# A change to a kernel

A Trainium2 kernel in Tile. Each change is traced through the code before it is run; then its result is given, and at the end why.

## The inputs

From the reference program:

~~~python
D_MODEL = 1024
BATCH = 1
SEQ = 512
DEPTH = 2
CHUNK = 64
N_MIXERS = 2
HEAD_SIZE = 64
N_HEADS = D_MODEL // HEAD_SIZE
D_FF = 4 * D_MODEL
CONV_WIDTH = 3
D_DECAY_LORA = 64
D_AAA_LORA = 64
D_MV_LORA = 32
D_GATE_LORA = 160
N_CONV_LAYERS = (DEPTH + 1) // 2
N_RWKV_LAYERS = DEPTH // 2
N_VRES = max(N_RWKV_LAYERS - 1, 0)
N_MOD = 6
NORM_EPS = 1e-6
GN_EPS = 64e-5
N_A_LAYERS = DEPTH // 2
N_B_LAYERS = DEPTH - N_A_LAYERS
GDN_HEADS = 8
GDN_DK = 128
GDN_DV = 128
GDN_KDIM = GDN_HEADS * GDN_DK
GDN_VDIM = GDN_HEADS * GDN_DV
QKV_DIM = 2 * GDN_KDIM + GDN_VDIM
GDN_PROJ_DIM = QKV_DIM + GDN_VDIM + 2 * GDN_HEADS
CONV_WIDTH_2 = 4
SB_HEADS = 8
SB_DH = D_MODEL // SB_HEADS
SB_DIM = SB_HEADS * SB_DH
Q_BLOCK = 128
D_FF_2 = -(-8 * D_MODEL // (3 * 256)) * 256
EPS = 1e-6
_drawn_inputs = setup_inputs
def setup_inputs(seed=0):
    out = dict(first_inputs(seed))
    for name, value in second_inputs(seed + 1).items():
        if name != "x":
            out[name + "_2"] = value
    return out
def setup_inputs(seed=0):
    import zlib
    import numpy as np
    out = dict(_drawn_inputs(seed))
    spreads = {}
    factors = {'rw_w1': 8.0,
     'rw_w2': 8.0,
     'rw_a0': 7.363,
     'rw_a1': 7.137,
     'rw_a2': 7.176,
     'rw_k_k': 2.97,
     'rw_ln_w': 7.011,
     'rw_ln_b': 8.0,
     'attn_norm_2': 5.245,
     'ffn_norm_2': 5.213,
     'gdn_o_gain_2': 8.0,
     'kv_norm_2': 24.507,
     'k_gain_2': 24.186,
     'sb_q_gain_2': 23.656}
    for name, (base, spread) in spreads.items():
        noise = np.random.default_rng([zlib.crc32(name.encode()), seed]).standard_normal(out[name].shape)
        drawn = base * np.exp(spread * noise) if base else spread * noise
        out[name] = __import__('jax').numpy.asarray(drawn.astype(out[name].dtype))
    for name, factor in factors.items():
        out[name] = (out[name] * factor).astype(out[name].dtype)
    return out
~~~

## The kernel

This version passes the check below. Parts that the changes do not touch are left out, as marked.

~~~python
from contextlib import ExitStack
import numpy as np
import concourse.bass as bass
import concourse.tile as tile
from concourse import mybir
from concourse._compat import with_exitstack
F32 = mybir.dt.float32
F32R = mybir.dt.float32r
AF = mybir.ActivationFunctionType
ALU = mybir.AluOpType
P = 128
S = 512
D = 1024
KD = 8
# ... lines 15 to 33 left out
VEC = {n: i * KD for i, n in enumerate(_vec_names())}
NVEC = len(VEC) * KD
VEC_OG = NVEC
VEC_KG = NVEC + 1
VEC_QG = NVEC + 2
NVEC += 3
CST = {}
_c = 0
# ... lines 42 to 48 stand in the diff
NCST = _c
def _consts():
    c = np.zeros((P, NCST), np.float32)
    i = np.arange(P)
    def put(n, a):
        o, w = CST[n]
        c[:, o:o + w] = a
    blk = (i[:, None] // 64) == (i[None, :] // 64)
    put("ident", np.eye(P))
    put("bd1", blk)
    put("hsel", blk[:, ::64])
    put("bdc", np.eye(P) - blk / 64.0)
    put("bdm", blk / 64.0)
    put("strict_bd", blk & (i[:, None] < i[None, :]))
    put("incl_st", (i[:, None] % 64) <= i[None, :64])
    put("addm", np.where(i[None, :] >= i[:, None], 0.0, NEG))
# ... lines 65 to 74 stand in the diff
    kt = k // P
    return np.ascontiguousarray(w.reshape(kt, P, m // bc, bc).transpose(2, 1, 0, 3)).reshape(m // bc, P, kt * bc)
def _cols(*ws, width=P):
    n = ws[0].shape[1] // width
    return np.concatenate([w[:, j * width:(j + 1) * width] for j in range(n) for w in ws], axis=1)
def _feat(v):
    return np.asarray(v).reshape(KD, P).T
def layout(I):
    I = {k: np.asarray(v) for k, v in I.items()}
    A = {}
    A["x"] = np.ascontiguousarray(I["x"][0].T.reshape(KD, P, S).transpose(1, 0, 2))
    vec = np.zeros((P, NVEC), np.float32)
    def put(n, v):
        vec[:, VEC[n]:VEC[n] + KD] = _feat(v)
# ... lines 89 to 126 left out
        sl = slice(m * P, (m + 1) * P)
# ... lines 128 to 154 left out
NRAW = 4
NSPL = 2
PSB = {"mm": 2, "pA": 2, "pB": 2, "pC": 1, "pO": 1}
class Ctx:
    pass
class Kern:
    def __init__(self, ctx, tc, A, out):
        self.ctx, self.tc, self.nc, self.A, self.out = ctx, tc, tc.nc, A, out
        self.const = ctx.enter_context(tc.tile_pool(name="const", bufs=1))
        self.wp = ctx.enter_context(tc.tile_pool(name="wp", bufs=3))
        self.pp = ctx.enter_context(tc.tile_pool(name="pp", bufs=1, space=bass.MemoryType.PSUM))
# ... lines 166 to 179 left out
    def C(self, n):
        if n in self.fill:
            return self.fill[n][:, :]
        o, w = CST[n]
        return self.cst[:, o:o + w]
    def V(self, n, k=None):
        o = VEC[n]
        return self.vec[:, o:o + KD] if k is None else self.vec[:, o + k:o + k + 1]
    def phase(self, name):
        st = ExitStack()
        self.tmp = st.enter_context(self.tc.tile_pool(name="t" + name, bufs=2))
        return st
    def t(self, pool, tag, shape=(P, S), dt=F32, bufs=None):
        if tag in ("c0", "c1", "c2"):
            bufs = 1
        return pool.tile(list(shape), dt, tag=tag, name=tag, bufs=bufs)
    def ps(self, tag):
        return self.pp.tile([P, S], F32, tag=tag, name=tag, bufs=PSB[tag])
    def psa(self, tag="pA"):
        return self.ps("pA")
    def psm(self):
        return self.ps("mm")
    def wstream(self, src, kt=KD):
        nc = self.nc
        for ap in src:
            raw = self.t(self.wp, "raw", (P, KD, P), F32, NRAW)
            rv = raw[:, :kt, :]
            nc.sync.dma_start(rv, ap.rearrange("p (k c) -> p k c", k=kt))
            yield self.wsplit(rv, kt)
    def wsplit(self, rv, kt=KD, n=P):
        hi = self.t(self.wp, "whi", (P, KD, P), F32R, NSPL)[:, :kt, :n]
        lo = self.t(self.wp, "wlo", (P, KD, P), F32R, NSPL)[:, :kt, :n]
        self.split(rv, hi, lo)
        return hi, lo
    def mm(self, w, ahi, alo, ps=None, kt=KD, start=True, stop=True, msz=P):
        nc = self.nc
        hi, lo = w
# ... lines 217 to 227 left out
        ps = [self.psm(), self.psm()]
# ... lines 229 to 234 left out
    def tiles(self, ws, n, ahi, alo):
        for p in self.mm2(ws, ahi, alo):
            yield p
        for _ in range(n - 2):
            yield self.mm(next(ws), ahi, alo)
    def pmul(self, out, a, b, op=ALU.mult):
        self.nc.gpsimd.tensor_tensor(out, a, b, op)
# ... lines 242 to 245 left out
        hi = [self.t(pool, f"{tag}h{k}", (P, S), F32R, bufs) for k in range(n)]
        lo = [self.t(pool, f"{tag}l{k}", (P, S), F32R, bufs) for k in range(n)]
# ... lines 248 to 252 left out
        self.last_act = nc.scalar.activation(e, c, AF.Silu)
# ... lines 254 to 258 left out
        for kk in range(2):
# ... lines 260 to 268 left out
        ps = self.psa("adaps")
# ... lines 270 to 274 left out
        for _ in range(n):
# ... lines 276 to 286 left out
    def rstd(self, ps, eps, out=None, scale=-0.5, tag="t1"):
        nc = self.nc
        l = self.t(self.tmp, tag)
        nc.scalar.activation(l, ps, AF.Ln, bias=self.C(eps))
        r = out if out is not None else self.t(self.tmp, "t2" if tag == "t1" else "c2")
        nc.scalar.activation(r, l, AF.Exp, scale=scale)
        return r
# ... lines 294 to 296 left out
        nc.scalar.activation(t, r, AF.Square, scale=float(np.sqrt(0.5)))
        nc.vector.scalar_tensor_tensor(t, ps, eps, t, ALU.add, ALU.mult)
        nc.vector.scalar_tensor_tensor(r, t, 1.5, r, ALU.subtract, ALU.mult, reverse0=True)
        return r
    def norm_rstd(self, out=None):
        ps = self.psa("normps")
# ... lines 303 to 307 left out
        sh, sc = self.mod[i][3 * j], self.mod[i][3 * j + 1]
        G = self.t(self.tmp, "G", (P, KD))
        nc.vector.scalar_tensor_tensor(G, sc, 1.0, self.V(f"norm_g{i}{j}"), ALU.add, ALU.mult)
        hi, lo = (None, None) if keep is not None else self.acts(pool, tag)
# ... lines 312 to 321 left out
        hi, lo = self.acts(pool, tag)
# ... lines 323 to 326 left out
    def add_x(self, ps, m, gate=None, last=None):
# ... lines 328 to 335 left out
        nc, A = self.nc, self.A
# ... lines 337 to 370 left out
        ws = self.tiles(self.wstream([self.A[name][b] for b in range(8)]), 8, yh, yl)
# ... lines 372 to 374 left out
    def out_proj2(self, name, pool, tag, Y, gate=None):
        src = self.A[name]
# ... lines 377 to 383 left out
        raw = self.t(self.wp, "raw", (P, KD, P), F32, NRAW)
        self.nc.sync.dma_start(raw, src[:, :, n * P:].rearrange("b p c -> p b c"))
        hi, lo = self.wsplit(raw)
# ... lines 387 to 391 left out
        nc, A = self.nc, self.A
# ... lines 393 to 419 left out
            down(3, prev)
    def table(self, after=None, name="natural_log_exp_and_others"):
        if after is None:
            self.nc.scalar.preload_act_table_set(name)
# ... lines 424 to 499 stand in the diff
                self.rwkv_proj(pool, scr, mr, nrm)
            yk = outer.enter_context(tc.tile_pool(name="ry", bufs=1))
            Y = [self.t(yk, f"y{k}") for k in range(KD)]
            with self.phase("rb"), tc.tile_pool(name="rb", bufs=1) as pool:
                self.table(self.last_act)
                omk = self.t(pool, "omk", (P, KD))
                nc.vector.tensor_scalar(omk, self.V("k_a"), -1.0, 1.0, ALU.mult, ALU.add)
                one65 = self.t(pool, "one65", (P, 8, 65))
# ... lines 508 to 522 stand in the diff
    def rwkv_proj(self, pool, scr, mr, nrm):
        nc, A = self.nc, self.A
        tt, stt, ts = nc.vector.tensor_tensor, nc.vector.scalar_tensor_tensor, nc.vector.tensor_scalar
        act = nc.scalar.activation
        def T(tag, shape=(P, S), bufs=1):
            return self.t(pool, tag, shape, F32, bufs)
        rr = self.norm_rstd()
        sh, scl = self.mod[1][0], self.mod[1][1]
        G = self.t(self.tmp, "G", (P, KD))
# ... lines 532 to 549 left out
        def lora(j, c0, ns, ps, start=True, stop=True):
# ... lines 551 to 570 left out
        def kout(m, ps):
# ... lines 572 to 574 left out
            sq = self.t(self.tmp, "t0")
            act(sq, t, AF.Square, scale=self.V("k_k", m))
            pk = self.psa()
            for c in range(4):
                nc.tensor.matmul(pk[:, 2 * c:2 * c + 2], sq[:, c * P:(c + 1) * P], self.C("hsel"), start=True, stop=True)
            ts(nrm[:, m, :], pk[:, 0:8], 1e-24, None, ALU.max)
        def w2(m, c0):
            raw = self.t(self.wp, "raw", (P, KD, P), F32, NRAW).rearrange("p k c -> p (k c)")[:, :256]
            nc.sync.dma_start(raw, A["l2"][m][:, c0:c0 + 256])
# ... lines 584 to 589 stand in the diff
                ps = self.psa("lo2")
# ... lines 591 to 597 stand in the diff
            ps = self.psa("lo2")
            for q, (a, b) in enumerate(((wh, Tg[0]), (wh, Tg[1]), (wl, Tg[0]))):
                nc.tensor.matmul(ps, a[:, 0:P], b, start=q == 0, stop=False)
            nc.vector.tensor_copy(wh[64:96, P:], wl[64:96, P:].bitcast(F32))
            nc.tensor.matmul(ps, wh[0:96, P:], Tg2[0:96, :], start=False, stop=True)
            t = self.t(self.tmp, "t2")
# ... lines 604 to 606 left out
        ws = self.tiles(self.wstream(wk), 8, *mr)
        for m in range(2):
            kout(m, next(ws))
        pw = self.ps("pB")
        lora(1, 0, (P,), (pw,), stop=False)
        kout(2, next(ws))
        lora(4, P, (P,), (pw,), start=False)
        kout(3, next(ws))
        Tw, Ta = small(AF.Tanh, pw[0:64, :]), small(AF.Copy, pw[64:P, :])
        pg, pg2 = self.ps("pB"), self.ps("pC")
# ... lines 617 to 625 left out
        nc.scalar.copy(Tg2[0:32, :], t[0:32, :])
        nc.scalar.copy(Tg2[64:96, :], t[0:32, :])
        tt(Tg2[32:64, :], t[0:32, :], Tg2[0:32, :].bitcast(F32), ALU.subtract)
        mix(3, mv)
        for m in range(5, 8):
            lora2(2 * m - 10)
            lora2(2 * m - 9)
# ... lines 633 to 639 stand in the diff
        for m in range(KD):
            t = self.t(self.tmp, "t2")
# ... lines 642 to 791 stand in the diff
                                                                   space=bass.MemoryType.DRAM) as dp:
            rb = self.t(pool, "rfin")
            self.norm_rstd(rb)
            fa = self.t(pool, "fa", (P, KD))
            nc.vector.tensor_tensor(fa, self.V("final_g"), self.V("attn_norm0"), ALU.mult)
            ah, al = self.gained(pool, lambda k: fa[:, k:k + 1], "a")
# ... lines 798 to 800 left out
            r12 = self.t(pool, "r12")
# ... lines 802 to 813 left out
                nc.tensor.matmul(pt[:, c * 16:(c + 1) * 16], ab[:, c * P:(c + 1) * P], self.C("ident")[:16, :16],
                                 start=True, stop=True)
# ... lines 816 to 827 left out
            pt = self.psa("gt")
# ... lines 829 to 831 left out
            ngc = self.t(pool, "ngc", (P, 4, 8))
            gc = pt[:, 0:32].rearrange("p (c h) -> p c h", c=4)
            nc.scalar.activation(ngc, gc, AF.Copy, scale=-1.0)
            kdc = self.t(pool, "kdc", (P, 4, 8))
            nc.vector.tensor_tensor(kdc, pt[:, 32:64].rearrange("p (c h) -> p c h", c=4), ngc, ALU.add)
            nc.scalar.activation(kdc, kdc, AF.Exp)
            pr = self.psa("gr")
            for c in range(4):
                nc.tensor.matmul(pr[0:8, c * P:(c + 1) * P], g[:, c, :], self.C("tri_incl"), start=True, stop=True)
            gcr = self.t(pool, "gcr", (8, S))
            nc.scalar.copy(gcr, pr[0:8, :])
            ber = self.t(pool, "ber", (8, S))
            self.sigmoid(ber, ab[0:8, :])
            rows = dp.tile([2, 8, S], F32, name="rows")
            nc.sync.dma_start(rows[0], gcr)
# ... lines 847 to 859 stand in the diff
        e = self.t(pool, tag, shape)
        nc.scalar.activation(e, z, AF.Abs)
        nc.scalar.activation(e, e, AF.Exp, scale=-1.0)
        nc.scalar.activation(e, e, AF.Ln, bias=self.C("one"))
        nc.vector.scalar_tensor_tensor(out, z, 0.0, e, ALU.max, ALU.add)
        return e
    def sigmoid(self, e, c, eng=None):
        nc = self.nc
        n = e.shape[0]
        (eng or nc.gpsimd).tensor_scalar(e, c, -40.0, None, ALU.max)
        nc.scalar.activation(e, e, AF.Exp, scale=-1.0)
        nc.scalar.activation(e, e, AF.Ln, bias=self.C("one")[:n])
        nc.scalar.activation(e, e, AF.Exp, scale=-1.0)
    def silu(self, pool, c):
# ... lines 874 to 880 stand in the diff
            return self.t(pool, tag, shape, F32, bufs)
        def v3(a):
            return a.rearrange("p (c t) -> p c t", c=4)
        gcb, beb = T("gcb"), T("beb")
        nc.sync.dma_start(gcb, rows[0, hd:hd + 1, :].to_broadcast([P, S]))
        nc.sync.dma_start(beb, rows[1, hd:hd + 1, :].to_broadcast([P, S]))
# ... lines 887 to 890 left out
        for c in range(4):
            nc.scalar.activation(Dm[:, c * P:(c + 1) * P], gcb[:, c * P:(c + 1) * P], AF.Exp,
                                 bias=ngc[:, c, hd:hd + 1])
        s = {}
        for t in "qkv":
# ... lines 896 to 904 left out
            if t != "v":
# ... lines 906 to 909 left out
                rr = self.rstd(pn, "eps6")
                stt(c, c, 128.0 ** -0.5 if t == "q" else 1.0, rr, ALU.mult, ALU.mult)
        ps = self.mm(next(ws), ah, al)
# ... lines 913 to 918 left out
        LT, At = T("LT"), T("At", bufs=2)
        pk, pq = self.psa("pk"), self.psa("pq")
        for c in range(4):
            sl = slice(c * P, (c + 1) * P)
            nc.tensor.matmul(pk[:, sl], k[:, sl], kb[:, sl], start=True, stop=True)
            nc.tensor.matmul(pq[:, sl], k[:, sl], q[:, sl], start=True, stop=True)
        tt(At, pq, Dm, ALU.mult)
        tt(v3(Dm), v3(Dm), self.C("strict")[:, None, :].to_broadcast([P, 4, P]), ALU.mult)
        stt(LT, pk, -1.0, Dm, ALU.mult, ALU.mult)
        pk, pv = self.psa("pkt"), self.psa("pvt")
# ... lines 929 to 936 stand in the diff
            nc.scalar.activation(bv[:, sl], pv[:, sl], AF.Copy, scale=beta[:, c, hd:hd + 1])
# ... lines 938 to 944 stand in the diff
            sl = slice(c * P, (c + 1) * P)
            pp = self.ps("pC")
            pr, pu, pS = pp[:, 0:P], pp[:, P:2 * P], pp[:, 2 * P:3 * P]
            if c > 0:
                nc.tensor.matmul(pr, ke[:, sl], Sst, start=True, stop=True)
                rhs = T("rhs", (P, P), 2)
                tt(rhs, bv[:, sl], pr, ALU.subtract)
# ... lines 952 to 954 left out
            U = T("U", (P, P), 2)
            nc.scalar.copy(U, pu)
            if c < 3:
                nc.tensor.matmul(pS, kd[:, sl], U, start=True, stop=True)
                Sn = T("S", (P, P), 2)
# ... lines 960 to 970 left out
        sq = self.t(self.tmp, "c1")
        nc.scalar.activation(sq, o, AF.Square)
        pn = self.ps("pC")
        nc.tensor.matmul(pn, self.C("ones128"), sq, start=True, stop=True)
        rr = self.rstd(pn, "eps6", tag="c1")
        tt(o, o, rr, ALU.mult)
        stt(o, o, self.vec[:, VEC_OG:VEC_OG + 1], z, ALU.mult, ALU.mult)
    def ffn(self, i, last=False):
        nc, A = self.nc, self.A
# ... lines 980 to 1019 left out
        nc, A, tc = self.nc, self.A, self.tc
# ... lines 1021 to 1035 left out
    def sb_head(self, pool, h, ws, ka, qa, rb, qg, O):
        nc = self.nc
        tt, stt = nc.vector.tensor_tensor, nc.vector.scalar_tensor_tensor
        def T(tag, shape=(P, S), bufs=1):
            return self.t(pool, tag, shape, F32, bufs)
        def normed(ps, tag, gain):
            a = T(tag, bufs=2)
            tt(a, ps, rb, ALU.mult)
            sq = self.t(self.tmp, "t0")
            nc.scalar.activation(sq, a, AF.Square)
            pn = self.psa("pn")
            nc.tensor.matmul(pn, self.C("ones128"), sq, start=True, stop=True)
            rr = self.refine(self.rstd(pn, "eps6"), pn, 1e-6)
            stt(a, a, gain, rr, ALU.mult, ALU.mult)
            return a
        R = self.t
        k = normed(self.mm(next(ws), *ka), "sk", self.vec[:, VEC_KG:VEC_KG + 1])
        ps = self.mm(next(ws), *ka)
        v = T("sv")
        tt(v, ps, rb, ALU.mult)
        q = normed(self.mm(next(ws), *qa), "sq", qg)
# ... lines 1057 to 1063 stand in the diff
        acc = None
        att = [None] * 4
        ones, suf = self.sbc
        for i in range(3, -1, -1):
            n = S - i * P
            sl = slice(i * P, S)
            pz = self.ps("pB")
# ... lines 1071 to 1078 left out
            pc = self.ps("pC")
# ... lines 1080 to 1108 left out
        order = [(i, j, b) for i in range(2) for j in jord for b in range(4)]
# ... lines 1110 to 1162 left out
~~~

## The check

Each version is built for the chip and then run in the instruction-level simulator with its race detector on. The run must end, and the outputs must be finite and agree with the reference within bounds. A version can fail by a data race, a semaphore race, a deadlock, NaN or inf, wrong values, a read of memory that it has not written, or a refusal by the build. The simulator fills memory that was never written with NaN and refuses most reads of bytes that still belong to an earlier tile. Tile gives a tile its slot at its first write; tiles of one tag take their slots in the order in which the code first writes them, while other ready work may be reordered; a deadlock over slots is found when the kernel is built.

## Change 1, to the kernel above

~~~diff
--- before.py
+++ after.py
@@ -42,7 +42,7 @@
 for _n, _w in (
     ("ident", 128), ("bd1", 128), ("hsel", 2), ("bdc", 128), ("bdm", 128),
     ("strict_bd", 128), ("incl_st", 64), ("addm", 128), ("strict", 128), ("tri_incl", 128), ("suffix", 128),
-    ("lv16", 128), ("lv32", 128), ("lv64", 128),
+    ("lv2", 128), ("lv4", 128), ("lv8", 128), ("lv16", 128), ("lv32", 128), ("id64", 64), ("lc1", 64),
     ):
     CST[_n] = (_c, _w)
     _c += _w
@@ -65,10 +65,14 @@
     put("strict", i[:, None] < i[None, :])
     put("tri_incl", i[:, None] <= i[None, :])
     put("suffix", i[:, None] > i[None, :])
-    for b in (16, 32, 64):
+    for b in (1, 2, 4, 8, 16, 32):
         same = (i[:, None] // (2 * b)) == (i[None, :] // (2 * b))
         m = same & ((i[:, None] // b) % 2 == 1) & ((i[None, :] // b) % 2 == 0)
-        put(f"lv{b}", m)
+        if b > 1:
+            put(f"lv{b}", m)
+        else:
+            put("lc1", m.T[:, :64] + m.T[:, 64:])
+    put("id64", np.eye(P)[:, :64] + np.eye(P)[:, 64:])
     return c
 def _blocks(w, bc=P):
     k, m = w.shape
@@ -424,76 +428,60 @@
         else:
             with self.tc.issue_after(after.ins):
                 self.nc.scalar.preload_act_table_set(name)
-    def inv_scratch(self, dp, n, bufs=2):
-        nc = self.nc
-        sc = []
-        z = self.t(self.wp, "raw", (P, KD, P), F32, NRAW).rearrange("p k c -> p (k c)")[:, :129]
-        nc.gpsimd.memset(z, 0.0)
-        for i in range(bufs):
-            d1 = dp.tile([n * 129 * P], F32, name=f"ivd{i}")
-            d2 = dp.tile([n * 129 * P], F32, name=f"ive{i}")
-            nc.sync.dma_start(d2[:].rearrange("(n p c) -> p n c", n=n, p=P), z[:, None, :].to_broadcast([P, n, 129]))
-            sc.append((d1, d2))
-        return sc
-    def tri_inv(self, pool, sc, LT, n, top):
+    def inv_steps(self, pool, L1, LT, LB, n, XF, top, bufs=2):
         nc = self.nc
         tt = nc.vector.tensor_tensor
-        d1, d2 = sc
-        def diag(d):
-            return d[:].rearrange("(u z) -> u z", z=2064)[:, 0:2048].rearrange("u (r k) -> u r k", k=P)[:, :, 0:16]
-        def full(d):
-            return d[:].rearrange("(c z) -> c z", z=129 * P)[:, 0:P * P].rearrange("c (p k) -> p c k", k=P)
-        nm = 8 * n
-        nc.sync.dma_start(full(d1), LT)
-        M = self.t(pool, "ivM", (nm, 16, 16))
-        nc.sync.dma_start(M, diag(d1))
-        X16 = self.t(pool, "ivX16", (nm, 16, 16))
-        T16 = self.t(pool, "ivT16", (nm, 16, 16))
-        nc.gpsimd.memset(X16, 0.0)
-        nc.gpsimd.memset(X16.rearrange("p i j -> p (i j)")[:, 0:256:17], 1.0)
-        for j in range(15):
-            k = 15 - j
-            self.pmul(T16[:, :k, :j + 1], M[:, j, j + 1:][:, :, None].to_broadcast([nm, k, j + 1]),
-                      X16[:, j, :j + 1][:, None, :].to_broadcast([nm, k, j + 1]))
-            self.pmul(X16[:, j + 1:, :j + 1], X16[:, j + 1:, :j + 1], T16[:, :k, :j + 1], ALU.add)
-        nc.sync.dma_start(diag(d2), X16)
-        X = self.t(pool, "ivX", (P, n, P), bufs=2 if top == 32 else 1)
-        nc.sync.dma_start(X, full(d2))
-        XT = self.t(pool, "ivXT", (P, n, P), bufs=2)
-        def flip():
-            nc.vector.transpose(XT.rearrange("p n c -> p (n c)"), X.rearrange("p n c -> p (n c)"))
-        flip()
-        b = 16
-        while b <= top:
-            msk = self.C(f"lv{b}")[:, None, :].to_broadcast([P, 4, P])
-            for h in range(0, n, 4):
-                def prod(lhsT, rhs, o):
-                    ps = self.ps("pB").rearrange("p (n c) -> p n c", n=4)
-                    for q in range(4):
-                        nc.tensor.matmul(ps[:, q], lhsT[:, h * (lhsT is not T) + q], rhs[:, o + q], start=True, stop=True)
-                    return ps
-                T = None
-                pt = prod(LT, X, h)
-                T = self.t(pool, "ivT", (P, 4, P))
-                tt(T, pt, msk, ALU.mult)
-                if b > 16:
-                    p2 = prod(T, XT, h)
-                if b < top:
-                    p1 = prod(XT, T, 0)
-                    tt(X[:, h:h + 4], p1, X[:, h:h + 4], ALU.add)
-                if b > 16:
-                    tt(XT[:, h:h + 4], p2, XT[:, h:h + 4], ALU.add)
-            if b == 16:
-                flip()
+        X = self.t(pool, "ivX", (P, n, 64), bufs=bufs)
+        XT = self.t(pool, "ivXT", (P, n, 64), bufs=bufs)
+        def flip(o, i):
+            nc.vector.transpose(o.rearrange("p n c -> p (n c)"), i.rearrange("p n c -> p (n c)"))
+        def halves(ps):
+            v = ps.rearrange("p (e n c) -> p e n c", e=2, n=n)
+            return v[:, 0], v[:, 1]
+        self.pmul(XT, L1, self.C("id64")[:, None, :].to_broadcast([P, n, 64]), ALU.add)
+        flip(X, XT)
+        yield
+        yield
+        b = 2
+        while b <= 32:
+            pt, p2 = halves(self.ps("pB"))
+            msk = self.C(f"lv{b}").rearrange("p (h c) -> p h c", h=2)[:, None, :, :].to_broadcast([P, n, 2, 64])
+            T = self.t(pool, "ivT", (P, n, 2, 64))
+            for q in range(n):
+                nc.tensor.matmul(pt[:, q], LB[:, q], X[:, q], start=True, stop=True)
+            yield
+            tt(T, pt[:, :, None, :].to_broadcast([P, n, 2, 64]), msk, ALU.mult)
+            yield
+            for q in range(n):
+                nc.tensor.matmul(p2[:, q], T[:, q].rearrange("p h c -> p (h c)"), XT[:, q], start=True, stop=True)
+            yield
+            if b == 32 and top == 64:
+                p1, pe = halves(self.ps("pB"))
+                for q in range(n):
+                    nc.tensor.matmul(p1[0:64, q], XT[0:64, q], T[0:64, q, 0, :], start=True, stop=True)
+                tt(X[0:64], X[0:64], p1[0:64], ALU.add)
+            if b < 32:
+                tt(XT, XT, p2, ALU.add)
+                flip(X, XT)
+            else:
+                for h in range(2):
+                    pr = slice(64 * h, 64 * h + 64)
+                    tt(XF[pr, :, pr], XT[pr], p2[pr], ALU.add)
+            yield
             b *= 2
-        return XT
+        if top == 64:
+            for q in range(n):
+                nc.tensor.matmul(p1[64:P, q], LT[0:64, q, 64:P], X[0:64, q], start=True, stop=True)
+            nc.scalar.copy(X[64:P], p1[64:P])
+            for q in range(n):
+                nc.tensor.matmul(pe[0:64, q], X[64:P, q], XF[64:P, q, 64:P], start=True, stop=True)
+            nc.scalar.copy(XF[0:64, :, 64:P], pe[0:64])
     def rwkv(self):
         nc, A, tc = self.nc, self.A, self.tc
         with ExitStack() as outer:
             dp = outer.enter_context(tc.tile_pool(name="rd", bufs=1, space=bass.MemoryType.DRAM))
             scr = {n: [dp.tile([P, S], F32, name=f"s{n}{m}") for m in range(KD)] for n in "kvwag"}
             keep = outer.enter_context(tc.tile_pool(name="rk", bufs=1))
-            sc = self.inv_scratch(dp, 4)
             nrm = self.t(keep, "nrm", (P, KD, 8))
             mr = self.acts(keep, "mr")
             with self.phase("ra"), tc.tile_pool(name="ra", bufs=1) as pool:
@@ -508,15 +496,13 @@
                 nc.gpsimd.memset(one65, 1.0)
                 nc.gpsimd.memset(one65[:, :, 0:1], 0.0)
                 bds, q = {}, 0
-                for n in ("A", "B", "K", "V", "NB", "NK"):
-                    bds[n] = [self.t(pool, f"bd{n}{i}", (P, 4, 2, 64)) for i in range(1 if n in "BK" else 2)]
+                for n in ("A", "B", "K", "V", "NB", "NK", "X", "S", "U"):
+                    bds[n] = [self.t(pool, f"bd{n}{i}", (P, 1 if n in "SU" else 4, 2, 64))
+                              for i in range(1 if n in "BK" else 2)]
                     for z in bds[n]:
                         (nc.vector if q % 2 else nc.gpsimd).memset(z, 0.0)
                         q += 1
-                ws = self.tiles(self.wstream([A["rkv"][b] for b in range(8)]), 8, *mr)
-                self.nunit = 0
-                for m in range(KD):
-                    self.wkv_pair(pool, m, next(ws), scr, sc, bds, nrm, omk, one65, Y)
+                self.wkv(pool, self.wstream([A["rkv"][b] for b in range(8)]), mr, scr, bds, nrm, omk, one65, Y)
                 self.sqtag = "c0"
                 self.out_proj2("rwo", keep, "mr", Y, self.mod[1][2])
                 self.sqtag = "t0"
@@ -584,6 +570,7 @@
             hl = [self.t(pool, f"l2{x}", (P, 256), F32R, 2) for x in "hl"]
             self.split(raw, *hl)
             return hl
+        sig = []
         def lora2(m):
             wh, wl = w2(m, 0)
             for nm, T2, c0 in (("w", Tw, 0), ("a", Ta, P)):
@@ -591,7 +578,7 @@
                 nc.tensor.matmul(ps, wh[:, c0:c0 + P], T2, start=True, stop=False)
                 nc.tensor.matmul(ps, wl[0:64, c0:c0 + P], T2[0:64, :], start=False, stop=True)
                 t = self.t(self.tmp, "t1")
-                self.last_act = act(t, ps, AF.Sigmoid, bias=self.V(nm + "0", m))
+                sig.append(act(t, ps, AF.Sigmoid, bias=self.V(nm + "0", m)))
                 nc.sync.dma_start(scr[nm][m], t)
         def gate2(m):
             wh, wl = w2(m, 256)
@@ -633,7 +620,10 @@
             kout(m, next(ws))
         lora2(6)
         lora2(7)
-        self.last_act = act(nrm[:, :, :], nrm[:, :, :], AF.Sqrt)
+        with ExitStack() as es:
+            for i in sig:
+                es.enter_context(self.tc.issue_after(i.ins))
+            self.last_act = act(nrm[:, :, :], nrm[:, :, :], AF.Sqrt)
         nc.vector.reciprocal(nrm[:, :, :], nrm[:, :, :])
         ws = self.tiles(self.wstream(wv), 8, *mv)
         mix(0, mr)
@@ -642,150 +632,277 @@
             nc.scalar.copy(t, next(ws))
             nc.sync.dma_start(scr["v"][m], t)
             gate2(m)
-    def wkv_pair(self, pool, m, rps, scr, sc, bds, nrm, omk, one65, Y):
-        nc = self.nc
-        tt, stt = nc.vector.tensor_tensor, nc.vector.scalar_tensor_tensor
-        act = nc.scalar.activation
+    def wkv(self, pool, ws, mr, scr, bds, nrm, omk, one65, Y):
+        nc = self.nc
+        tt, stt, ts = nc.vector.tensor_tensor, nc.vector.scalar_tensor_tensor, nc.vector.tensor_scalar
+        act, mmul = nc.scalar.activation, nc.tensor.matmul
         DEC = float(np.exp(-0.5))
+        pr, un, wq = {}, {}, [next(ws)]
         def T(tag, shape=(P, S), bufs=1):
             return self.t(pool, tag, shape, F32, bufs)
         def v3(t):
             return t.rearrange("p (c t) -> p c t", c=8)
         def f2(t):
             return t.rearrange("p c t -> p (c t)")
-        k, a, v = T("ldk"), T("lda", bufs=2), T("ldv", bufs=2)
-        lw = T("ldw", (P, 8, 65))
-        nc.gpsimd.memset(lw[:, :, 0:1], 0.0)
-        nc.sync.dma_start(lw[:, :, 1:65], v3(scr["w"][m][:]))
-        for t, n in ((k, "k"), (a, "a"), (v, "v")):
-            nc.sync.dma_start(t, scr[n][m])
-        r = T("rr")
-        nc.scalar.copy(r, rps)
-        cs, cm = T("cs", (P, 8, 65)), T("cm", (P, 8, 65))
-        nc.vector.tensor_tensor_scan(f2(cs), f2(one65), f2(lw), 0.0, ALU.mult, ALU.add)
-        tt(cm, cs, cs[:, :, 32:33].to_broadcast([P, 8, 65]), ALU.subtract)
-        ep, em = cs, lw[:, :, 1:65]
-        act(ep, cm, AF.Exp, scale=-DEC)
-        act(em, cm[:, :, 1:65], AF.Exp, scale=DEC)
-        fc = T("fc", (P, 8), 2)
-        tt(fc[:, 0:7], cm[:, 0:7, 64], cm[:, 1:8, 0], ALU.subtract)
-        act(fc[:, 0:7], fc[:, 0:7], AF.Exp, scale=-DEC)
-        pn = self.psa()
-        nb = T("nb")
-        nv = nrm[:, m, :][:, :, None].to_broadcast([P, 8, 64])
-        nc.scalar.copy(v3(nb), nv)
-        for c in range(4):
-            sl = slice(c * P, (c + 1) * P)
-            nc.tensor.matmul(pn[:, sl], nb[:, sl], self.C("ident"), start=True, stop=True)
-        kk = nb
-        stt(kk, k, self.V("k_k", m), pn, ALU.mult, ALU.mult)
-        k2 = T("k2", bufs=2)
-        act(k2, a, AF.Identity, scale=self.V("k_a", m), bias=omk[:, m:m + 1])
-        tt(k2, k2, k, ALU.mult)
-        ar = T("ar", (P, 8, 2, 64), 2)
-        stt(ar[:, :, 0, :], v3(kk), -1.0, ep[:, :, 0:64], ALU.mult, ALU.mult)
-        tt(ar[:, :, 1, :], v3(r), ep[:, :, 1:65], ALU.mult)
-        bo = r
-        stt(bo, r, self.V("r_k", m), k2, ALU.mult, ALU.mult)
-        pb = self.psa("pb")
-        nc.tensor.matmul(pb, self.C("bd1"), bo, start=True, stop=True)
-        bov = T("bov", bufs=2)
-        tt(bov, pb, v, ALU.mult)
-        tt(a, kk, a, ALU.mult)
-        tt(v3(a), v3(a), em, ALU.mult)
-        tt(v3(k2), v3(k2), em, ALU.mult)
-        yps = self.ps("pO")
-        st = None
-        for u in range(2):
-            st = self.wkv_half(pool, u, a, k2, v, ar, fc, sc, bds, yps, st)
-        g = T("ldg")
-        nc.sync.dma_start(g, scr["g"][m])
-        y = self.t(self.tmp, "c0")
-        nc.scalar.copy(y, yps)
-        pc = self.ps("pC")
-        nc.tensor.matmul(pc, self.C("bdc"), y, start=True, stop=True)
-        sq = self.t(self.tmp, "c1")
-        act(sq, pc, AF.Square)
-        yc = self.t(self.tmp, "c0")
-        nc.scalar.copy(yc, pc)
-        pv = self.ps("pC")
-        nc.tensor.matmul(pv, self.C("bdm"), sq, start=True, stop=True)
-        rr = self.rstd(pv, "epsg", tag="c1")
-        tt(yc, yc, rr, ALU.mult)
-        act(yc, yc, AF.Identity, bias=self.V("ln_b", m), scale=self.V("ln_w", m))
-        self.pmul(yc, yc, bov, ALU.add)
-        self.pmul(Y[m], g, yc)
-    def wkv_half(self, pool, u, a, k2, v, ar, fc, sc, bds, yps, Sb):
-        nc = self.nc
-        tt, stt, ts = nc.vector.tensor_tensor, nc.vector.scalar_tensor_tensor, nc.vector.tensor_scalar
-        def T(tag, shape=(P, S), bufs=1):
-            return self.t(pool, tag, shape, F32, bufs)
-        def v3(t):
-            return t.rearrange("p (c t) -> p c t", c=8)
-        un = self.nunit
-        self.nunit += 1
-        bd = {n: b[un % len(b)] for n, b in bds.items()}
-        c4 = slice(4 * u, 4 * u + 4)
-        def diag(n, src):
+        def diag(u, n, src):
+            z = bds[n][u % len(bds[n])]
             for h in range(2):
-                pr = slice(64 * h, 64 * h + 64)
-                (nc.scalar.copy if h else nc.vector.tensor_copy)(bd[n][pr, :, h, :], src[pr])
-        LT, MakT = T("LT", (P, 4, P), 2), T("MakT", (P, 4, P), 3)
-        MrbT, MrkT = T("MrbT", (P, 4, 64), 3), T("MrkT", (P, 4, 64), 3)
-        sbd4 = self.C("strict_bd").rearrange("p (h t) -> p h t", h=2)[:, None, :, :].to_broadcast([P, 4, 2, 64])
-        inc4 = self.C("incl_st")[:, None, :].to_broadcast([P, 4, 64])
-        for n, src, dA, dR in (("B", a, LT, MrbT), ("K", k2, MakT, MrkT)):
-            diag(n, v3(src)[:, c4, :])
-            pg = self.psa("pg")
+                p = slice(64 * h, 64 * h + 64)
+                (nc.scalar.copy if h else nc.vector.tensor_copy)(z[p, :, h, :], src[p])
+            return z.rearrange("p c h t -> p c (h t)")
+        def proj(m):
+            hi, lo = wq.pop()
+            ps = pr[m, "r"] = self.psm()
+            for k in range(KD):
+                if k == 4 and m < KD - 1:
+                    wq.append(next(ws))
+                for j, (a, b) in enumerate(((hi, mr[0]), (hi, mr[1]), (lo, mr[0]))):
+                    mmul(ps, a[:, k, :], b[k], start=k == 0 and j == 0, stop=k == KD - 1 and j == 2)
+                    yield
+        def factors(m):
+            k, a, v = T("ldk"), T("lda", bufs=2), T("ldv", bufs=2)
+            lw = T("ldw", (P, 8, 65))
+            nc.gpsimd.memset(lw[:, :, 0:1], 0.0)
+            nc.sync.dma_start(lw[:, :, 1:65], v3(scr["w"][m][:]))
+            for t, n in ((k, "k"), (a, "a"), (v, "v")):
+                nc.sync.dma_start(t, scr[n][m])
+            yield
+            yield
+            nb = T("nb")
+            nc.scalar.copy(v3(nb), nrm[:, m, :][:, :, None].to_broadcast([P, 8, 64]))
+            cs = T("cs", (P, 8, 65))
+            nc.vector.tensor_tensor_scan(f2(cs), f2(one65), f2(lw), 0.0, ALU.mult, ALU.add)
+            mid = T("mid", (P, 8))
+            nc.vector.tensor_copy(mid, cs[:, :, 32])
+            yield
+            pn = self.psa()
             for c in range(4):
-                nc.tensor.matmul(pg[:, c * P:(c + 1) * P], bd[n][:, c].rearrange("p h t -> p (h t)"),
-                                 ar[:, 4 * u + c].rearrange("p a t -> p (a t)"), start=True, stop=True)
-            p4 = pg.rearrange("p (c a t) -> p c a t", c=4, a=2)
-            tt(dA.rearrange("p c (h t) -> p c h t", h=2), p4[:, :, 0:1, :].to_broadcast([P, 4, 2, 64]), sbd4, ALU.mult)
-            tt(dR, p4[:, :, 1, :], inc4, ALU.mult)
-        XT = self.tri_inv(pool, sc[un % 2], LT, 4, 32)
-        diag("A", ar[:, c4, 0, :])
-        for src, n in ((a, "NB"), (k2, "NK"), (v, "V")):
-            pt = self.psa("pt")
-            for c in range(2):
-                nc.tensor.matmul(pt[:, c * P:(c + 1) * P], src[:, (2 * u + c) * P:(2 * u + c + 1) * P],
-                                 self.C("ident"), start=True, stop=True)
-            p4 = pt[:, 0:256].rearrange("p (c h f) -> p c h f", c=2, h=2)
-            for e in range(2):
+                nc.tensor.transpose(pn[:, c * P:(c + 1) * P], nb[:, c * P:(c + 1) * P], self.C("ident"))
+            yield
+            self.pmul(cs, cs, mid[:, :, None].to_broadcast([P, 8, 65]), ALU.subtract)
+            kk = nb
+            stt(kk, k, self.V("k_k", m), pn, ALU.mult, ALU.mult)
+            k2 = T("k2", bufs=2)
+            act(k2, a, AF.Identity, scale=self.V("k_a", m), bias=omk[:, m:m + 1])
+            yield
+            yield
+            self.pmul(k2, k2, k)
+            fc = T("fc", (P, 8), 2)
+            tt(fc[:, 0:7], cs[:, 0:7, 64], cs[:, 1:8, 0], ALU.subtract)
+            ep = lw
+            act(ep, cs, AF.Exp, scale=-DEC)
+            yield
+            yield
+            em = cs[:, :, 1:65]
+            act(fc[:, 0:7], fc[:, 0:7], AF.Exp, scale=-DEC)
+            act(em, em, AF.Exp, scale=DEC)
+            self.pmul(a, kk, a)
+            ar = T("ar", (P, 8, 2, 64), 2)
+            stt(ar[:, :, 0, :], v3(kk), -1.0, ep[:, :, 0:64], ALU.mult, ALU.mult)
+            yield
+            yield
+            self.pmul(v3(a), v3(a), em)
+            r = T("rr")
+            nc.scalar.copy(r, pr.pop((m, "r")))
+            yield
+            yield
+            tt(ar[:, :, 1, :], v3(r), ep[:, :, 1:65], ALU.mult)
+            yield
+            yield
+            stt(r, r, self.V("r_k", m), k2, ALU.mult, ALU.mult)
+            yield
+            pb = self.psa("pb")
+            mmul(pb, self.C("bd1"), r, start=True, stop=True)
+            yield
+            self.pmul(v3(k2), v3(k2), em)
+            bov = T("bov", bufs=2)
+            tt(bov, pb, v, ALU.mult)
+            pr[m] = a, k2, v, ar, fc, bov
+            yield
+            yield
+            yield from gram(2 * m, a, k2, ar)
+            for _ in range(8):
+                yield
+            yield from gram(2 * m + 1, a, k2, ar)
+        def gram(u, a, k2, ar):
+            c4 = slice(4 * (u % 2), 4 * (u % 2) + 4)
+            sbd4 = self.C("strict_bd").rearrange("p (h t) -> p h t", h=2)[:, None, :, :].to_broadcast([P, 4, 2, 64])
+            inc4 = self.C("incl_st")[:, None, :].to_broadcast([P, 4, 64])
+            LT, MakT = T("LT", (P, 4, P), 2), T("MakT", (P, 4, P), 3)
+            MrbT, MrkT = T("MrbT", (P, 4, 64), 3), T("MrkT", (P, 4, 64), 3)
+            L1 = T("L1", (P, 4, 64), 2)
+            for n, src, dA, dR in (("B", a, LT, MrbT), ("K", k2, MakT, MrkT)):
+                z = diag(u, n, v3(src)[:, c4, :])
+                yield
+                pg = self.psa("pg")
+                for c in range(4):
+                    mmul(pg[:, c * P:(c + 1) * P], z[:, c], ar[:, c4][:, c].rearrange("p a t -> p (a t)"),
+                         start=True, stop=True)
+                yield
+                p4 = pg.rearrange("p (c a t) -> p c a t", c=4, a=2)
+                if n == "B":
+                    tt(L1, p4[:, :, 0, :], self.C("lc1")[:, None, :].to_broadcast([P, 4, 64]), ALU.mult)
+                tt(dA.rearrange("p c (h t) -> p c h t", h=2), p4[:, :, 0:1, :].to_broadcast([P, 4, 2, 64]), sbd4,
+                   ALU.mult)
+                tt(dR, p4[:, :, 1, :], inc4, ALU.mult)
+                yield
+                yield
+            un[u] = LT, L1, MakT, MrbT, MrkT
+        def inverse(u):
+            LT, L1 = un[u][:2]
+            XF = bds["X"][u % 2].rearrange("p c h t -> p c (h t)")
+            yield from self.inv_steps(pool, L1, LT, LT, 4, XF, 32, 1)
+        def copies(u):
+            a, k2, v, ar = pr[u // 2][:4]
+            un[u, "A"] = diag(u, "A", ar[:, 4 * (u % 2):4 * (u % 2) + 4, 0, :])
+            V = un[u, "V"] = T("V", (P, 4, 64), 2)
+            yield
+            for src, n in ((a, "NB"), (k2, "NK"), (v, "V")):
+                pt = self.psa("pt")
+                z = bds[n][u % 2]
+                for c in range(2):
+                    o, i = pt[:, c * P:(c + 1) * P], src[:, (2 * (u % 2) + c) * P:(2 * (u % 2) + c + 1) * P]
+                    if n == "V":
+                        mmul(o, i, self.C("bdc"), start=True, stop=True)
+                    else:
+                        nc.tensor.transpose(o, i, self.C("ident"))
+                yield
+                p4 = pt[:, 0:256].rearrange("p (c h f) -> p c h f", c=2, h=2)
+                for e in range(2):
+                    for h in range(2):
+                        p, pe = slice(64 * h, 64 * h + 64), p4[64 * e:64 * e + 64, :, h, :]
+                        nc.scalar.copy(z[p, e::2, h, :], pe)
+                        if n == "V":
+                            nc.scalar.copy(V[p, e::2, :], pe)
+                yield
+                yield
+                yield
+        def chain(u):
+            MakT, MrbT, MrkT = un[u][2:]
+            ar, fc = pr[u // 2][3:5]
+            V, A = un[u, "V"], un[u, "A"]
+            XF, VB, NB, NK = (bds[n][u % 2].rearrange("p c h t -> p c (h t)") for n in ("X", "V", "NB", "NK"))
+            if u % 2 == 0:
+                pr["y"] = self.ps("pO")
+                pr["S"] = None
+            yps = pr["y"]
+            late = []
+            for c in range(4):
+                cg = 4 * (u % 2) + c
+                pp = self.ps("pC")
+                pr1, pu, pS = pp[:, 0:64], pp[:, 64:P], pp[:, P:P + 64]
+                if cg > 0:
+                    S0, S0b = pr["S"]
+                    mmul(pr1, A[:, c], S0, start=True, stop=False)
+                mmul(pr1, MakT[:, c], V[:, c], start=cg == 0, stop=True)
+                yield
+                rhs = T("rhs", (P, 64), 2)
+                nc.scalar.copy(rhs, pr1)
+                yield
+                mmul(pu, XF[:, c], rhs, start=True, stop=True)
+                yield
+                U, Ub = T("U", (P, 64), 2), bds["U"][cg % 2][:, 0]
+                nc.vector.tensor_copy(U, pu)
                 for h in range(2):
-                    nc.scalar.copy(bd[n][64 * h:64 * h + 64, e::2, h, :], p4[64 * e:64 * e + 64, :, h, :])
-        bdm = {n: bd[n].rearrange("p c h t -> p c (h t)") for n in ("A", "V", "NB", "NK")}
-        for c in range(4):
-            cg = 4 * u + c
-            pp = self.ps("pC")
-            pr1, pu, pS = pp[:, 0:P], pp[:, P:2 * P], pp[:, 2 * P:3 * P]
-            if cg > 0:
-                nc.tensor.matmul(pr1, bdm["A"][:, c], Sb, start=True, stop=False)
-            nc.tensor.matmul(pr1, MakT[:, c], bdm["V"][:, c], start=cg == 0, stop=True)
-            rhs = T("rhs", (P, P), 2)
-            nc.scalar.copy(rhs, pr1)
-            nc.tensor.matmul(pu, XT[:, c], rhs, start=True, stop=True)
-            U = T("U", (P, P), 2)
-            nc.vector.tensor_copy(U, pu)
-            if cg < 7:
-                nc.tensor.matmul(pS, bdm["NK"][:, c], bdm["V"][:, c], start=True, stop=False)
-                nc.tensor.matmul(pS, bdm["NB"][:, c], U, start=False, stop=True)
+                    nc.scalar.copy(Ub[64 * h:64 * h + 64, h], pu[64 * h:64 * h + 64])
                 f = fc[:, cg:cg + 1]
-                Sn = T("S", (P, P), 2)
+                if 0 < cg < 7:
+                    Sf = T("Sf", (P, 64))
+                    act(Sf, S0, AF.Copy, scale=f)
+                yield
+                if cg < 7:
+                    mmul(pS, NK[:, c], V[:, c], start=True, stop=False)
+                    mmul(pS, NB[:, c], U, start=False, stop=True)
+                def out(c=c, cg=cg, Ub=Ub, S0b=S0b if cg else None):
+                    yo = yps[:, cg * 64:(cg + 1) * 64]
+                    mmul(yo, VB[:, c], MrkT[:, c], start=True, stop=False)
+                    if cg > 0:
+                        mmul(yo, S0b, ar[:, cg, 1, :], start=False, stop=False)
+                    mmul(yo, Ub.rearrange("p h t -> p (h t)"), MrbT[:, c], start=False, stop=True)
+                late.append(out)
                 if cg > 0:
-                    Sf = T("Sf", (P, P), 2)
-                    nc.scalar.activation(Sf, Sb, AF.Copy, scale=f)
-                    stt(Sn, pS, f, Sf, ALU.mult, ALU.add)
-                else:
-                    ts(Sn, pS, f, None, ALU.mult)
-            yo = yps[:, cg * 64:(cg + 1) * 64]
-            nc.tensor.matmul(yo, bdm["V"][:, c], MrkT[:, c], start=True, stop=False)
-            if cg > 0:
-                nc.tensor.matmul(yo, Sb, ar[:, cg, 1, :], start=False, stop=False)
-            nc.tensor.matmul(yo, U, MrbT[:, c], start=False, stop=True)
-            if cg < 7:
-                Sb = Sn
-        return Sb
+                    while late:
+                        late.pop(0)()
+                yield
+                if cg < 7:
+                    Sn = T("S", (P, 64), 2)
+                    if cg > 0:
+                        stt(Sn, pS, f, Sf, ALU.mult, ALU.add)
+                    else:
+                        ts(Sn, pS, f, None, ALU.mult)
+                    Snb = bds["S"][cg % 2][:, 0]
+                    for h in range(2):
+                        nc.scalar.copy(Snb[64 * h:64 * h + 64, h], Sn[64 * h:64 * h + 64])
+                    pr["S"] = Sn, Snb.rearrange("p h t -> p (h t)")
+                yield
+        def norm(m):
+            yps, bov = pr["y"], pr[m][5]
+            g = T("ldg")
+            nc.sync.dma_start(g, scr["g"][m])
+            sq = self.t(self.tmp, "c1")
+            act(sq, yps, AF.Square)
+            yield
+            yield
+            yield
+            pv = self.psm()
+            mmul(pv, self.C("bdm"), sq, start=True, stop=True)
+            yield
+            rr = self.rstd(pv, "epsg", tag="c1")
+            yield
+            yield
+            yc = self.t(self.tmp, "c0")
+            tt(yc, yps, rr, ALU.mult)
+            act(yc, yc, AF.Identity, bias=self.V("ln_b", m), scale=self.V("ln_w", m))
+            yield
+            yield
+            self.pmul(yc, yc, bov, ALU.add)
+            yield
+            yield
+            self.pmul(Y[m], g, yc)
+        tc = self.tc
+        seen = len(nc.cur_bb.bb.instructions)
+        last = {}
+        engines = (nc.tensor.engine, nc.vector.engine, nc.scalar.engine, nc.gpsimd.engine)
+        nosync = mybir.DependencyInfo(mybir.DependencyClass.NoSync, mybir.DependencyReason.DATA)
+        def step(g):
+            if g is None:
+                return None
+            return g if next(g, self) is not self else None
+        NU = 2 * KD
+        W = 12
+        G = C = K = I = R = N = None
+        projs = [proj(m) for m in range(KD)]
+        for s in range(-2 * W - 5 - 24, NU * W + 8):
+            u, o = s // W, s % W
+            if o == 0:
+                C = chain(u) if 0 <= u < NU else None
+                K = copies(u + 1) if 0 <= u + 1 < NU else None
+                I = inverse(u + 1) if 0 <= u + 1 < NU else None
+                if u % 2 == 0 and u >= 2:
+                    N = norm(u // 2 - 1)
+            if (s + 29) % 24 == 0 and 0 <= (s + 29) // 24 < KD:
+                G = factors((s + 29) // 24)
+            I = step(I)
+            C = step(C)
+            N = step(N)
+            G = step(G)
+            K = step(K)
+            I = step(I)
+            C = step(C)
+            K = step(K)
+            N = step(N)
+            G = step(G)
+            if (s + 49) % 24 == 0 and 0 <= (s + 49) // 24 < KD:
+                R = projs[(s + 49) // 24]
+            R = step(R)
+            ins = nc.cur_bb.bb.instructions
+            for i in ins[seen:]:
+                if i.engine in engines:
+                    p = last.get(i.engine)
+                    if p is not None:
+                        tc.add_manual_dep(i, p, nosync, reason="slot order")
+                    last[i.engine] = i.name
+            seen = len(ins)
     def gdn(self):
         nc, A, tc = self.nc, self.A, self.tc
         with self.phase("gd"), tc.tile_pool(name="gd", bufs=1) as pool, tc.tile_pool(name="gdd", bufs=1,
@@ -847,13 +964,15 @@
             nc.sync.dma_start(rows[1], ber)
             O = [self.t(pool, f"o{k}") for k in range(KD)]
             ws = self.wstream([A["gin"][b] for b in range(32)])
-            sc = self.inv_scratch(dp, 4)
+            xf = [self.t(pool, f"xf{i}", (P, 4, P)) for i in range(2)]
+            for z in xf:
+                nc.gpsimd.memset(z, 0.0)
             pads = {t: [self.t(pool, f"pad{t}{i}", (P, S + 3)) for i in range(1)] for t in "qkv"}
             for t in "qkv":
                 for pdt in pads[t]:
                     nc.gpsimd.memset(pdt[:, 0:3], 0.0)
             for hd_ in range(8):
-                self.gdn_head(pool, hd_, ws, ah, al, r12, pads, rows, sc[hd_ % 2], beta, ngc, kdc, O)
+                self.gdn_head(pool, hd_, ws, ah, al, r12, pads, rows, xf[hd_ % 2], beta, ngc, kdc, O)
             self.out_proj2("gout", pool, "a", O)
     def softplus(self, out, z, pool, tag, shape, zlin=None):
         nc = self.nc
@@ -874,7 +993,7 @@
         e = self.t(self.tmp, "t2")
         self.sigmoid(e, c)
         self.nc.vector.tensor_tensor(c, c, e, ALU.mult)
-    def gdn_head(self, pool, hd, ws, ah, al, r12, pads, rows, sc, beta, ngc, kdc, O):
+    def gdn_head(self, pool, hd, ws, ah, al, r12, pads, rows, XT, beta, ngc, kdc, O):
         nc = self.nc
         tt, stt, ts = nc.vector.tensor_tensor, nc.vector.scalar_tensor_tensor, nc.vector.tensor_scalar
         def T(tag, shape=(P, S), bufs=1):
@@ -929,8 +1048,8 @@
         kd, bv = T("kd", bufs=2), T("bv", bufs=2)
         for c in range(4):
             sl = slice(c * P, (c + 1) * P)
-            nc.tensor.matmul(pk[:, sl], k[:, sl], self.C("ident"), start=True, stop=True)
-            nc.tensor.matmul(pv[:, sl], v[:, sl], self.C("ident"), start=True, stop=True)
+            nc.tensor.transpose(pk[:, sl], k[:, sl], self.C("ident"))
+            nc.tensor.transpose(pv[:, sl], v[:, sl], self.C("ident"))
         for c in range(4):
             sl = slice(c * P, (c + 1) * P)
             nc.scalar.activation(kd[:, sl], pk[:, sl], AF.Copy, scale=kdc[:, c, hd:hd + 1])
@@ -938,7 +1057,14 @@
         tt(q, q, egb, ALU.mult)
         ke = T("ke", bufs=2)
         tt(ke, kb, egb, ALU.mult)
-        XT = self.tri_inv(pool, sc, v3(LT), 4, 64)
+        LB = T("LB", (P, 4, P))
+        self.pmul(LB, v3(LT), self.C("bd1")[:, None, :].to_broadcast([P, 4, P]))
+        L1 = T("L1", (P, 4, 64))
+        for h in range(2):
+            pr = slice(64 * h, 64 * h + 64)
+            tt(L1[pr], v3(LT)[pr, :, pr], self.C("lc1")[pr, None, :].to_broadcast([64, 4, 64]), ALU.mult)
+        for _ in self.inv_steps(pool, L1, v3(LT), LB, 4, XT, 64):
+            pass
         po = self.ps("pO")
         Sst = None
         for c in range(4):
@@ -1057,7 +1183,7 @@
         pv = self.psa("pv")
         for c in range(4):
             sl = slice(c * P, (c + 1) * P)
-            nc.tensor.matmul(pv[:, sl], v[:, sl], self.C("ident"), start=True, stop=True)
+            nc.tensor.transpose(pv[:, sl], v[:, sl], self.C("ident"))
         vn = T("vn", bufs=2)
         nc.scalar.copy(vn, pv)
         po = self.ps("pO")
~~~

### Trace

1. The diff, hunk by hunk.
   - Constants: `lv64` goes; `lv2`, `lv4`, `lv8`, `id64` and `lc1` arrive (+384 columns).
   - `_consts`: the masks run from b=1, and the b=1 mask is stored transposed and folded to 64 columns.
   - `inv_scratch` and `tri_inv` become the generator `inv_steps` (tags ivX, ivXT, ivT; PSUM pB).
   - `rwkv`: the DRAM scratch goes; `bds` gains X, S and U; the eight `wkv_pair` calls become one `wkv`.
   - `rwkv_proj`: `issue_after` is placed over the sigmoids.
   - `wkv`: the generators proj, factors, gram, inverse, copies, chain and norm are interleaved by a slot loop with a manual order on each engine. Tags mm, pA, pB, pC, pO and many SBUF tags.
   - `gdn` and `gdn_head`: `xf`, `LB`, `L1` and PE transposes.
   - `sb_head`: PE transposes.

2. Masks. `lc1` is `m.T[:, :64] + m.T[:, 64:]`. For b=1, m holds (odd row, even column) within a pair, so `m.T` selects entries (even, odd) of LT. Both names are in CST with width 64, and `put` fills them. `lv1` is never requested, because `inv_steps` starts at b=2.

3. `inv_steps` algebra. `XT = L1 + id64` is the inverse transposed at block size 2. For q, `matmul(pt, LB, X)` gives L·X, compact because LB is block diagonal by 64. The mask spreads it to [P, n, 2, 64], and `T.T @ XT` adds X1ᵀL21ᵀX2ᵀ to XT. `flip` transposes 32×32 blocks and last runs at b=16, where blocks reach 32, so nothing crosses a block. At b=32 the result goes to XF. The half-bank views fill 2·4·64 = 512 fp32, one bank. Every product is one start/stop matmul, so clearing the bank's written bits harms no open group.

4. Top 64 (gdn). p1[0:64] completes X11, then `p1[64:P]` = L21·X11 uses rows 0:64 and columns 64:P, which fit row and column tiles at 0 and 64. `pe[0:64]` uses X[64:P] with XF[64:P, q, 64:P], which the b=32 loop with h=1 wrote. `xf` was memset, so its lower left block is zero. This closes.

5. Chain algebra. V is taken through `bdc`, so the values are centred per head. The recurrence is linear in the value columns, so yps is already centred, and norm needs only `bdm` of the square. `bov` uses the uncentred v, as before. The compact S, U and V go with block-diagonal left operands: those from `bds`, whose off-diagonal halves were memset, and for V also `MakT`, which gram masks with `strict_bd`. The default `S0b if cg else None` avoids an unbound name at cg=0.

6. Are the generator lengths enough? chain has 6 yields per chunk, 24 in all, against 24 calls per 12 slots. `inv_steps` has 2 + 5·4 = 22. copies has 13. factors(m) starts at s = 24m−29: `pr[m]` is set at call 16 (s = 24m−21), `un[2m]` at call 27 (s = 24m−16), `un[2m+1]` at call 43 (s = 24m−8). inverse(2m) and copies(2m) begin at 24m−12, the odd ones at 24m. The producers come first.

7. Does an SBUF tag run dry under the fixed engine order? `ar` (2 slots): pair m+2 writes at call 8, s = 24m+23, in the first G step. The last reader of pair m is chain(2m+1) call 22, the first C step of that slot, and C precedes G. That holds, narrowly. `fc`: the last read is at 24m+20, the rewrite at 24m+22.
   `bov`: pair m+2 writes at 24m+27, while norm(m) reads at call 8, s = 24m+28. The DVE write would wait for a Pool add. That add needs only `tt(yc, ...)` and `act(yc, ...)` of norm call 6, emitted at s = 24m+27 in N before G, and no Pool instruction between them depends on the stalled write. There is a stall, but no cycle.

8. mm (2 slots). proj(m) writes from 24m−49 to 24m−26 and factors reads it at 24m−24. norm(m) takes a slot at 24m+25. proj(m+2) was read at 24m+24, so one slot is free. proj(m+4) at 24m+47 takes the slot norm has left. This closes.

9. pO (1 slot), the tile passed through `pr["y"]`. It is set in chain: `if u % 2 == 0: pr["y"] = self.ps("pO")`, ahead of the first yield. It is read in norm: `yps, bov = pr["y"], pr[m][5]`, also ahead of its first yield. Both functions are generators, so these lines run at the first `next`, not at the calls `C = chain(u)` and `N = norm(u // 2 - 1)`. Which `next` comes first?
   At s=24, o=0, u=2: C = chain(2) and N = norm(0). The slot body runs `I = step(I)`, `C = step(C)`, `N = step(N)`. So chain(2) call 0 replaces `pr["y"]` with pair 1's fresh tile, and norm(0) call 0 then picks up that fresh tile. Pair 0's tile, filled by chain(0) and chain(1), has no name left in `pr`.

10. When is the fresh tile first written? The writes are in `out`, deferred in `late` at cg=0 and popped at cg=1, chain call 10, s=29. norm(0) emits `act(sq, yps, AF.Square)` at s=24 and `tt(yc, yps, rr, ALU.mult)` at call 6, s=27. Both reads come before any write to the tile they name.
    A middle trip, s=96: chain(8) replaces the tile and norm(3) reads it unwritten. The last trip, s=192: u=16 gives C=None, so norm(7) reads the right tile. Pairs 0 to 6 therefore read a tile nothing has written.

11. Could the same physical bank rescue it? pO has one slot, so the old values may sit in that bank. But a tile receives its slot at its first write, and these reads belong to a tile with no write yet; bytes there still belong to pair 0's tile, and such a read is refused. No dependency ties `sq` to the matmuls of pair 0 either, as they wrote another tile. No printed line closes this.

12. Remaining places. The fp32 transposes in `gdn_head` and `sb_head` write fp32 PSUM with the same identity and values. The Trainium skill's PSUM page says that transposes write the input dtype uncast, which fits F32 tiles. `issue_after` over the sigmoids only orders ACT. SBUF in the rwkv phase shrinks by about as much as it gains, and the full total cannot be formed.

13. Weighing. The premature read by norm is certain on every schedule, because it follows from Python's order of `next` calls. How the builder treats a read of a tile without a slot could make it a refusal or a slot deadlock instead, but the fault itself is a read of a tile before it is written. The forecast is a failure as an unwritten or foreign read, in norm(0).

Verdict before the run: it reads memory that it has not written, or goes out of bounds (chance of passing: 6 in 100).

### Result

The version failed with a data race.

~~~text
PsumBankConflict: PSUM bank conflict (core 0): Activation READ(pO_6772) and the earlier PE WRITE(pO_6299) both use PSUM bank 7, partitions 0-31, and nothing orders them: the earlier instruction is PE instruction #3294 and engine Activation is only synchronized with PE instructions through #3291.
Prior Instruction I-6759 :  PE Matmult out=[dt.float32@pO_6299_set+448:[[512, 128], [1, 64]]] in=[dt.float32@ar_6072_set+960:[[1024, 128], [1, 64]], dt.float32@bdS0_5996_set:[[128, 128], [1, 128]]] start_tensor_calc=False stop_tensor_calc=False tile_size=(128, 128) tile_position=(0, 0)  update:S[PE_49]+=2
Current Instruction I-6778 : ACT Activation wait:S[DMAHW2_49]>=576 out=[dt.float32@c1_6777_set:[[512, 128], [1, 512]]] in=[dt.float32@pO_6772_set:[[512, 128], [1, 512]], 0, 1, 0] func=ActivationFunctionType.Square  update:S[Activation_49]++1
~~~

## Trying a fix

Steps 9 and 10 found it: pO_6772 is chain(2)'s fresh tile, read by norm(0)'s Square (I-6778); pO_6299 is pair 0's tile, which PE wrote in bank 7 (I-6759). Keying `pr["y"]` by pair gives each norm its own tile.

~~~diff
--- before.py
+++ after.py
@@ -784,7 +784,7 @@
             XF, VB, NB, NK = (bds[n][u % 2].rearrange("p c h t -> p c (h t)") for n in ("X", "V", "NB", "NK"))
             if u % 2 == 0:
-                pr["y"] = self.ps("pO")
+                pr["y", u // 2] = self.ps("pO")
                 pr["S"] = None
-            yps = pr["y"]
+            yps = pr["y", u // 2]
             late = []
             for c in range(4):
@@ -837,5 +837,5 @@
                 yield
         def norm(m):
-            yps, bov = pr["y"], pr[m][5]
+            yps, bov = pr["y", m], pr[m][5]
             g = T("ldg")
             nc.sync.dma_start(g, scr["g"][m])
~~~

Square and the multiply by `rr` now depend on their own pair's matmuls. The one pO slot suffices: norm(0) last reads at s=27, and chain(2) first writes its tile at s=29. The multiply needs only PE work emitted before s=29, so the fixed engine order closes no cycle. The main risk is a later fault the stop at norm(0) hid, in the remaining pairs or `gdn_head`; the algebra recounted there holds, which favours a pass. Chance of passing: 80 in 100.

The patched version passed the check.

The run confirms that all of `rwkv`, `gdn_head` and `sb_head` gets through the check with the pair's tile named; it was not run on a chip. The patch cures the fault: `norm` reads the tile its own chains filled, and the added order is the data dependency itself. It gives up no part of the change, nor the intended overlap of `norm` with the next `chain`. No other printed place shows the same slip.

## Why change 1 failed

The deciding rule is the message's: accesses by two engines to one PSUM bank and partitions need an order between them. Dependencies followed the tiles, so the Square, given the wrong tile, got no wait on pair 0's last matmuls.

Before the change `wkv_pair` kept `yps` as a local of one call, so its copy depended on its own matmuls.

The Trainium skill's PSUM page states the same hazard: TensorE writing and ScalarE reading one bank and quadrant at once raises `PSUM_COLLISION` with wrong data. A chip is exposed too; not run.

The trace in hindsight. Steps 9 and 10 found the cause. Step 11 went wrong: "such a read is refused" is the check's rule, but the step took it as the outcome, although the same step had stated both deciding facts, that pO has one slot and that "No dependency ties `sq` to the matmuls of pair 0". The printed code then gives a conflict: chain(1) emits its cg=7 `out` in slot s=23, and norm(0) emits the Square at s=24 on another engine. Two such accesses to one bank and the same partitions that nothing orders are a race, and the race detector is part of the check. Whether the refusal would have come next is not known, since the race stopped the run first.

Step 13 repeats the assumption by naming only an unwritten or foreign read, a build refusal or a slot deadlock as outcomes. Step 6 miscounts two calls: counted from 0 as elsewhere, `un[2m]` is set at call 26 and `un[2m+1]` at call 42, not 27 and 43; the slots it gives, and its conclusion, stand. The closures in steps 7 and 8 agree with the pass of the patched version.

To carry over. When straight-line code becomes interleaved generators, check each value passed through a shared key by the order of the `next` calls in which it is set and read; here both were first calls. If a reader gets the wrong tile of a one-slot PSUM tag, ask first which engine's access to the old tile has lost its ordering.
